# A change to a kernel

A Trainium2 kernel in raw Bass. Each change is traced through the code before it is run; then its result is given, and at the end why.

## The inputs

From the reference program:

~~~python
D_MODEL = 1024
BATCH = 1
SEQ = 128
DEPTH = 1
DEC_BATCH = 1
DEC_SEQ = 128
PAST_LEN = 128
GRID_W = 64
D_S5 = 768
S5_H = 16
N_S5_GROUPS = D_S5 // S5_H
S5_STATE = 64
D_FNET = D_MODEL - D_S5
N_FNET_GROUPS = 4
FNET_GW = D_FNET // N_FNET_GROUPS
N_EXPERTS = 32
TOP_K = 4
D_FF = D_MODEL
SWIGLU_LIMIT = 7.0
SWIGLU_ALPHA = 1.702
RMS_EPS = 1e-6
DT_MIN = 1e-3
DT_MAX = 1e-1
POS_TEMP = 10000.0
kernel_name = 'hymba_s5_fnet_moe_diffusion_step'
_drawn_inputs = setup_inputs
def setup_inputs(seed: int = 0) -> dict:
    key = jax.random.key(seed)
    ks = jax.random.split(key, 32)
    f32 = jnp.float32
    def nrm(k, shape, scale):
        return scale * jax.random.normal(k, shape, f32)
    G, P, H, E, D = N_S5_GROUPS, S5_STATE, S5_H, N_EXPERTS, D_MODEL
    lam_im = jnp.broadcast_to(jnp.pi * jnp.arange(P, dtype=f32), (DEPTH, 2, G, P)) + nrm(ks[7], (DEPTH, 2, G, P), 0.01)
    return {
        'x_prompt': nrm(ks[0], (BATCH, SEQ, D), 1.0),
        'x_sample': nrm(ks[1], (DEC_BATCH, DEC_SEQ, D), 1.0),
        'c': nrm(ks[2], (DEC_BATCH, D), 1.0),
        'state_s5_re': nrm(ks[3], (DEC_BATCH, DEPTH, 2, G, P), 0.3),
        'state_s5_im': nrm(ks[4], (DEC_BATCH, DEPTH, 2, G, P), 0.3),
        'c_ctx': nrm(ks[5], (D,), 1.0),
        'w_ada': nrm(ks[6], (DEPTH, D, 6 * D), D ** -0.5),
        'b_ada': nrm(ks[8], (DEPTH, 6 * D), 0.01),
        'norm1_g': 1.0 + nrm(ks[9], (DEPTH, D), 0.02),
        'w_in': nrm(ks[10], (DEPTH, D, D), D ** -0.5),
        's5_lam_re': -0.5 + nrm(ks[11], (DEPTH, 2, G, P), 0.01),
        's5_lam_im': lam_im,
        's5_log_dt': jax.random.uniform(ks[12], (DEPTH, 2, G), f32, math.log(DT_MIN), math.log(DT_MAX)),
        's5_b_re': nrm(ks[13], (DEPTH, 2, G, P, H), (2 * H) ** -0.5),
        's5_b_im': nrm(ks[14], (DEPTH, 2, G, P, H), (2 * H) ** -0.5),
        's5_c_re': nrm(ks[15], (DEPTH, 2, G, H, P), (2 * P) ** -0.5),
        's5_c_im': nrm(ks[16], (DEPTH, 2, G, H, P), (2 * P) ** -0.5),
        's5_d': nrm(ks[17], (DEPTH, D_S5), 1.0),
        's5_w_glu': nrm(ks[18], (DEPTH, D_S5, D_S5), D_S5 ** -0.5),
        'w_fnet': nrm(ks[19], (DEPTH, N_FNET_GROUPS, FNET_GW, FNET_GW), FNET_GW ** -0.5),
        'w_out': nrm(ks[20], (DEPTH, D, D), D ** -0.5),
        'norm2_g': 1.0 + nrm(ks[21], (DEPTH, D), 0.02),
        'w_router': nrm(ks[22], (DEPTH, D, E), D ** -0.5),
        'b_router': nrm(ks[23], (DEPTH, E), 0.01),
        'w_gate': nrm(ks[24], (DEPTH, E, D, D_FF), D ** -0.5),
        'b_gate': nrm(ks[25], (DEPTH, E, D_FF), 0.01),
        'w_up': nrm(ks[26], (DEPTH, E, D, D_FF), D ** -0.5),
        'b_up': nrm(ks[27], (DEPTH, E, D_FF), 0.01),
        'w_down': nrm(ks[28], (DEPTH, E, D_FF, D), D_FF ** -0.5),
        'b_down': nrm(ks[29], (DEPTH, E, D), 0.01),
        'norm_f_g': 1.0 + nrm(ks[30], (D,), 0.02),
    }
def setup_inputs(seed=0):
    import zlib
    import numpy as np
    out = dict(_drawn_inputs(seed))
    spreads = {}
    factors = {'s5_lam_re': 3.835,
     'b_router': 3.139,
     'b_gate': 8.0,
     'b_up': 8.0,
     'b_down': 8.0,
     'norm_f_g': 2.764}
    for name, (base, spread) in spreads.items():
        noise = np.random.default_rng([zlib.crc32(name.encode()), seed]).standard_normal(out[name].shape)
        drawn = base * np.exp(spread * noise) if base else spread * noise
        out[name] = __import__('jax').numpy.asarray(drawn.astype(out[name].dtype))
    for name, factor in factors.items():
        out[name] = (out[name] * factor).astype(out[name].dtype)
    return out
~~~

## The kernel

This version passes the check below. Parts that the changes do not touch are left out, as marked.

~~~python
import math
from contextlib import ExitStack
import numpy as np
import concourse.bass as bass
from concourse import mybir
F32 = mybir.dt.float32
BF16 = mybir.dt.bfloat16
I32 = mybir.dt.int32
ALU = mybir.AluOpType
ACT = mybir.ActivationFunctionType
AX = mybir.AxisListType
P = 128
D = 1024
L = 128
KD = D // P
CH = 4
NC = L // CH
G = 48
NP = G // 2
HS = 16
ST = 64
DS5 = G * HS
NCT = DS5 // P
TC = 2 * NC
# ... lines 25 to 28 left out
HALF = 512
QU = D // 4
MODW = 256
# ... lines 32 to 37 left out
NSLOT = 12
SCRATCH = 1024
_C = {}
# ... lines 41 to 46 left out
def constant_tile(w_fnet):
# ... lines 48 to 52 left out
    ssel = np.zeros((P, P))
# ... lines 54 to 92 left out
def laid_out(x):
# ... lines 94 to 112 left out
    return [("constants", constant_tile(x['w_fnet'])), ("positions", position_table()),
            ("tokens", token_rows(x['x_prompt'][0], x['x_sample'][0])), ("params", params), ("b", bt), ("c", ct),
            ("rows", rows), ("skip", skip.reshape(2, HS, NP * HS)), ("w_ada", w_ada), ("w_in5", by_partition(x['w_in'][0][:, :DS5], KD)),
            ("w_inf", by_partition(x['w_in'][0][:, DS5:], KD)),
            ("w_glu", by_partition(w_glu, NCT)), ("w_out", by_partition(w_out, KD)),
            ("biases", np.tile(biases, (3, 1))), ("w_router", by_partition(x['w_router'][0], KD)),
            ("b_router", x['b_router']), ("w_gate", x['w_gate']), ("w_up", x['w_up']), ("w_down", down),
            ("norm_f_g", np.tile(x['norm_f_g'], (P, 1)))]
def build(nc, cst_d, pos_d, x_d, params_d, b_d, c_d, rows_d, skip_d, w_ada, w_in5, w_inf, w_glu, w_out, biases, w_router,
          b_router, w_gate, w_up, w_down, norm_f_g, y_prompt, y_sample, new_re, new_im):
    ctx = ExitStack()
    with ctx:
        BASE = 128 + SCRATCH
        SLOT = 4 * D * 4
        RING = BASE
        A_OFF = RING + 3 * SLOT
        B_OFF = A_OFF + 25344
        C_OFF = B_OFF + 24576
        W_OFF = C_OFF + 24576
        D_OFF = W_OFF + 18432
        U_OFF = D_OFF + 30720
        X_OFF = RING + 11 * SLOT
        HT_OFF = X_OFF + 8192
        F_OFF = RING + NSLOT * SLOT
        def at(name, off, shape, dt=F32):
            n = int(np.prod(shape[1:])) * (2 if dt == BF16 else 4)
            assert off + n <= 229344, name
            return nc.alloc_sbuf_tensor_at(name, shape, dt, offset=off)
        ring = [at(f"ring{i}", RING + i * SLOT, [P, 4, D]) for i in range(NSLOT)]
# ... lines 142 to 147 stand in the diff
        pos = at("pos", B_OFF + 12288, [P, 2, D])
        h_tok = at("h_tok", B_OFF + 12288, [P, 2, D])
        uc = at("uc", B_OFF + 12288, [64, G, CH, HS])
        KK = at("KK", B_OFF, [P, 5, NP, HS])
        ufT = at("ufT", B_OFF + 7680, [P, 2, 2, L])
        Zs = at("Zs", B_OFF + 9728, [P, 2, 2, 256])
        braw = at("braw", B_OFF, [96, 3, D])
# ... lines 155 to 159 left out
        w5 = at("w5", RING, [P, KD, DS5])
        wfn = at("wfn", RING + KD * DS5 * 4, [P, KD, D - DS5])
        rb = at("rb", RING, [P, 3, D])
        h_mid = at("h_mid", RING + 12288, [P, D])
        bb = at("bb", W_OFF, [P, 2, G, 3, HS])
        wglu = at("wglu", W_OFF, [P, NCT, DS5])
        ca = at("ca", D_OFF, [P, 2, 5, G, HS])
        wout = at("wout", RING + SLOT, [P, KD, D])
        U = at("U", U_OFF, [P, NP, TC])
        scan_p = at("scan_p", U_OFF + 6144, [P, 2, 2 * G])
        x_tok = at("x_tok", X_OFF, [P, 2, D])
        sc = at("sc", HT_OFF, [P, 16, G])
        Ap = at("Ap", HT_OFF + 3072, [P, 2, 5, G])
        P4 = at("P4", HT_OFF + 4992, [P, 2, CH, G])
        hT = at("hT", HT_OFF, [P, KD, 256])
        ycT = at("ycT", HT_OFF, [P, KD, 256])
        PT = at("PT", F_OFF, [P, 256])
        Fj = at("Fj", F_OFF + 1024, [P, 2, CH, G])
        Aj = at("Aj", F_OFF + 2560, [P, 2, CH, G])
# ... lines 179 to 184 stand in the diff
        CO = F_OFF + 8192 + 6144
        cst = at("cst", CO, [P, CW])
        CB = CO + _C["triu"][0] * 4
        otmp = at("otmp", CO + _C["ccbd"][0] * 4, [P, HALF])
        selT = at("selT", CB, [P, 2 * P])
        Xs = at("Xs", CB + 1024, [P, QU])
# ... lines 191 to 194 left out
        MD = CO + CW * 4
        mod = at("mod", MD, [P, 6 * MODW])
# ... lines 197 to 202 left out
        modT2 = at("modT2", CB + 1536, [P, 2, KD, 2])
# ... lines 204 to 206 left out
        wrs = at("wrs", MD, [P, KD, 2, NE])
        GA = MD + 6 * MODW * 4
        fso = at("fso", GA + 1856, [G, 2, P])
        gains = at("gains", GA, [P, 2, MODW])
# ... lines 211 to 227 left out
        wrt = at("wrt", GA + 3584 + 224, [P, KD, NE])
# ... lines 229 to 232 left out
        gfs = at("gfs", RING + HOME[0][0][0] * SLOT, [P, D])
        yo = at("yo", RING + SLOT, [P, 2, D])
        sq_end = at("sq_end", RING + SLOT + 8192, [P, 4, HALF])
        def C(name, rows=slice(None)):
            a, b = _C[name]
            return cst[rows, a:b]
        ps = ctx.enter_context(nc.psum_tensor("ps", [P, 8, HALF], F32))
        mods_dram = nc.dram_tensor("mod_rows_kept", [2, 3, D], F32, kind="Internal").ap()
        S = {}
        def sem(name):
            if name not in S:
                S[name] = ctx.enter_context(nc.semaphore(name))
# ... lines 245 to 252 stand in the diff
        for n_, k_ in STAGES:
            first[n_] = len(bank_of)
            for i_ in range(k_ if isinstance(k_, int) else len(k_)):
                b_ = len(bank_of) % NB if isinstance(k_, int) else k_[i_]
                bank_of.append(b_)
                turn_of.append(uses[b_])
                uses[b_] += 1
        bank_full = sem("bank_full")
        bank_drained = [sem(f"bank_drained{b}") for b in range(8)]
        def bank(stage, i=0):
            return ps[:, bank_of[first[stage] + i], :]
        def claim(pe, stage, i=0):
            n = first[stage] + i
            if turn_of[n]:
                pe.wait_ge(bank_drained[bank_of[n]], turn_of[n])
            return bank(stage, i)
        def filled(eng, stage, i=0):
            eng.wait_ge(bank_full, first[stage] + i + 1)
            return bank(stage, i)
        def drained(ins, stage, i=0):
            ins.then_inc(bank_drained[bank_of[first[stage] + i]], 1)
        def emptied(eng, stage, i=0):
            n = first[stage] + i
            eng.wait_ge(bank_drained[bank_of[n]], turn_of[n] + 1)
        OUT = [[ps[:, dq, tau * QU:(tau + 1) * QU] for dq in range(4)] for tau in range(2)]
        def out_half(h):
# ... lines 279 to 296 stand in the diff
        def mod_bank(j):
            b, col = ((5, 0), (7, 0), (6, 0), (6, 1), (7, 0), (5, 0))[j]
            return ps[:, b, col * MODW:(col + 1) * MODW]
        block = ctx.enter_context(nc.Block())
        def tok_rows(j, s):
            b = (j % 2) * 64 + s * 32
            return slice(b, b + 32), j // 2
# ... lines 304 to 316 left out
        def tile_of(turn, m, k):
            a, b = HOME[turn][m]
            return (ring[a] if k < 4 else ring[b])[:, k % 4] if apart(turn, m) else pairs[a][:, k]
        def whole(w):
            return w.rearrange("(p k) c -> p (k c)", k=KD)
# ... lines 322 to 330 left out
        def _(sp):
            def load(dst, src, s):
                sp.dma_start(dst, src).then_inc(sem(s), 16)
            def early(unit):
                h, turn = early_home[unit], early_turn[unit]
                if turn:
                    sp.wait_ge(early_used[h], turn)
                sp.dma_start(early_tile(unit)[:, :, :].rearrange("p k c -> p (k c)"), w_ada[unit[0], unit[1]])\
                    .then_inc(early_in[h], 16)
            load(PT[:, :], params_d, "params_in")
            load(cst[:, :], cst_d, "cst_in")
            load(x_tok[:, :, :].rearrange("p t d -> p (t d)"), x_d, "x_in")
            sp.wait_ge(sem("cleared"), 1)
            for j in range(2):
                load(pos[64 * j + 32:64 * j + 64, :, :].rearrange("p t d -> p (t d)"), pos_d[j], "pos_in")
            early((1, 0))
            early((1, 1))
            load(Bt[:, :, :, :].rearrange("p r g h -> p (r g h)"), b_d, "b_in")
            sp.wait_ge(sem("cleared"), 4)
# ... lines 350 to 360 stand in the diff
                load(skip[r0:r0 + 16, :, :].rearrange("p k h -> p (k h)"), skip_d[g2], "skip_in")
            load(wrt[:, :, :].rearrange("p k e -> p (k e)"), w_router, "route_in")
            sp.wait_ge(early_used[SPARE], 1)
# ... lines 364 to 370 stand in the diff
            for unit in ((4, 1), (5, 0), (5, 1)):
                early(unit)
            sp.wait_ge(sem("KK_ready"), 4)
            for jj in range(CH):
                lags(sp, 1, jj, 0, jj, 1, 5 - jj, "T_in")
# ... lines 376 to 379 left out
            load(wglu[:, :, :].rearrange("p k c -> p (k c)"), w_glu, "wglu_in")
            sp.wait_ge(bank_full, first["yf"] + 1)
            load(brt[:, :], b_router, "route_in")
            sp.wait_ge(sem("T_in"), 16 * N_T)
            sp.wait_ge(sem("T_half_in"), 16 * N_T)
            load(braw[:, :, :].rearrange("p n d -> p (n d)"), biases, "braw_in")
            for i in (1, 2):
                sp.wait_ge(early_used[i], seen[i])
            load(wout[:, :, :].rearrange("p k c -> p (k c)"), w_out, "wout_in")
# ... lines 389 to 393 left out
            def load_half(w, turn, b):
                sp.dma_start(ring[HOME[turn][2][b]][:, :, :].rearrange("p k c -> p (k c)"), half(w, b))\
# ... lines 396 to 401 left out
            sp.wait_ge(early_used[0], seen[0])
# ... lines 403 to 406 left out
            sp.wait_ge(bank_full, first["y"] + 3)
            prefetch(0, 0)
            sp.wait_ge(sem("bias_ready"), 1)
            sp.wait_ge(bank_full, first["zT"] + 3)
# ... lines 411 to 414 left out
            sp.wait_ge(bank_full, first["o3"] + 1)
# ... lines 416 to 419 left out
            sp.wait_ge(bank_full, first["lg1"] + 1)
# ... lines 421 to 464 left out
        def loc_out(copy, b, i, d):
            kb, r, g2 = i // 4, i // 2 % 2, i % 2
            at0, rows = g2 * G + 16 * kb, slice(64 * d, 64 * d + 64)
            chunks = b[rows].rearrange("p (c x) -> p c x", x=16)
            return copy(SL[rows, 1:NC + 1, r, at0:at0 + 16], chunks[:, ::-1, :] if d else chunks)
        def uc_out(copy, b, tau, n, jj):
            return copy(uc[:, 24 * n:24 * n + 24, 2 * tau + jj, :],
                        b[64 * jj:64 * jj + 64, 0:384].rearrange("p (g h) -> p g h", h=HS))
        def zt_out(copy, b, kb):
            return copy(zT[:, 2 * kb:2 * kb + 2, :].rearrange("p g (j x) -> p j g x", j=CH),
                        b.rearrange("p (j g x) -> p j g x", j=CH, g=2))
        def one_stream(a, s):
            return a.rearrange("p (a s c) -> p a s c", s=2, c=NC)[:, :, s, :]
        def state_rows(copy, t, d):
            rows = slice(64 * d, 64 * d + 64)
            chunks = slice(NC - 1 - t, NC - 5 - t if t < NC - 4 else None, -1) if d else slice(t, t + 4)
            return copy(SC[rows, :, :, :, :].rearrange("p r g k (s c) -> p (r g k s) c", c=NC)[:, :, chunks],
                        SL[rows, t:t + 4, :, :].rearrange("p t r x -> p (r x) t"))
        @block.gpsimd
        def _(pool):
            pool.memset(pos[:, :, :], 0.0).then_inc(sem("cleared"), 1)
# ... lines 486 to 493 stand in the diff
            for g2 in range(2):
                r0 = 64 * g2 + 32
                pool.tensor_tensor(KK[r0:r0 + 16, 0, :, :], KK[r0:r0 + 16, 0, :, :], skip[r0:r0 + 16, :, :], ALU.add)\
                    .then_inc(sem("skip_added"), 1)
            for jj in range(CH):
# ... lines 499 to 504 left out
            pool.tensor_tensor(mod[:, 4 * MODW:5 * MODW], mod[:, 4 * MODW:5 * MODW], gains[:, 1, :], ALU.mult)\
                .then_inc(sem("gs2_ready"), 1)
            pool.wait_ge(sem("mT_ready"), 1)
            for s in range(2):
                pool.tensor_tensor(wrs[:, :, s, :], wrt[:, :, :], modT2[:, 1, :, s].unsqueeze(2).broadcast_to([P, KD, NE]),
                                   ALU.mult).then_inc(sem("wrs_ready"), 1)
            pool.wait_ge(sem("rb_in"), 16 * 4)
            for tau in range(2):
                if tau:
                    pool.wait_ge(sem("h2_ready"), 2)
                    for b_ in range(2):
                        h = slice(b_ * HALF, (b_ + 1) * HALF)
# ... lines 517 to 521 left out
                for b_ in range(2):
                    pool.wait_ge(sem("hr_ready"), 2 if tau == 0 else 3 + b_)
                    h = slice(b_ * HALF, (b_ + 1) * HALF)
                    natural = lambda a: a.rearrange("p (r kk k) -> p r kk k", kk=4, k=2)
                    by_k = h2[:, tau, :].rearrange("p (kk r k) -> p r kk k", kk=4, k=2)[:, 64 * b_:64 * b_ + 64]
                    pool.tensor_tensor(by_k, natural(h_mid[:, h]), natural(rb[:, 1, h]), ALU.add)\
# ... lines 528 to 532 left out
        def _(pe):
            ident = C("ident")
# ... lines 535 to 537 left out
            def full(ins):
                ins.then_inc(bank_full, 1)
            def mod_half(j, b_):
                out = mod_bank(j)
                w = early_wait(pe, (j, b_))
                for k in range(4):
# ... lines 544 to 555 stand in the diff
                for q in range(4):
                    ins = pe.matmul(out[32 * q:32 * q + 32, :], ident[:, 32 * q:32 * q + 32], mod[:, j * MODW:(j + 1) * MODW],
                                    start=False, stop=True, skip_group_check=True)
                ins.then_inc(sem("mod_filled"), 1)
            def gt_bank(r, stage, i, at):
                b = claim(pe, stage, i)
                for n in range(4):
                    k = 4 * at + n
                    ins = tr(b[:, n * P:(n + 1) * P], gm[:, r, 2 * k:2 * k + 2, :, :].rearrange("p g j h -> p (g j h)"))
                full(ins)
            def turn_rows(b, j):
                for k in range(2):
                    c0 = j * MODW + k * P
                    ins = tr(b[:, k * P:(k + 1) * P], mod[:, c0:c0 + P])
                return ins
            pe.wait_ge(sem("cst_in"), 16)
            b = claim(pe, "m12")
            for t in range(2):
                wf = C("wfbd")[:, t * P:(t + 1) * P]
                pe.matmul(b[:, t * 256:t * 256 + P], C("ccbd"), wf, start=True, stop=True)
                ins = pe.matmul(b[:, t * 256 + P:(t + 1) * 256], C("nscbd"), wf, start=True, stop=True)
            full(ins)
            pe.wait_ge(sem("cs_ready"), 1)
            mod_half(1, 0)
            mod_half(1, 1)
            pe.wait_ge(sem("h_ready"), 2)
            for i in range(4):
                b = claim(pe, "hT", i)
                for k in range(2):
                    for tau in range(2):
# ... lines 586 to 619 stand in the diff
                b = claim(pe, "U", i)
                for n in range(8):
# ... lines 622 to 627 stand in the diff
            for kb in range(3):
                for r in range(2):
                    banks = [claim(pe, "loc", 4 * kb + 2 * r + g2) for g2 in range(2)]
                    for n in range(8):
                        k = 8 * kb + n
                        for g2 in range(2):
                            rows = slice(64 * g2, 64 * g2 + 64)
                            o = banks[g2].rearrange("p (c n s) -> p n s c", n=8, s=2)
                            ins = pe.matmul(o[:, n], GT[rows, r, k, :], U[rows, k, :].rearrange("p (s c) -> p s c", c=NC),
                                            start=True, stop=True)
                            if n == 7:
                                full(ins)
            mod_half(2, 1)
            mod_half(3, 0)
            pe.wait_ge(sem("wfn_in"), 16)
            b = claim(pe, "uf")
            for t in range(2):
                for k in range(KD):
                    ins = pe.matmul(b[:, t * 256:(t + 1) * 256], wfn[:, k, t * P:(t + 1) * P], hT[:, k, :],
                                    start=(k == 0), stop=(k == KD - 1))
            full(ins)
            mod_half(3, 1)
# ... lines 650 to 652 left out
            m12 = cst[:, _C["ccbd"][0]:_C["ccbd"][0] + 512]
# ... lines 654 to 710 left out
            turn_rows(ps[:, 7, 256:512], 4).then_inc(sem("mT_full"), 1)
# ... lines 712 to 721 left out
            pe.matmul(ps[0:2, 6, 0:NE], C("ones", slice(0, 1))[:, 0:2], brt[:, :], start=False, stop=True,
                      skip_group_check=True).then_inc(sem("lgr_full"), 1)
# ... lines 724 to 798 left out
            def gather(r):
                pe.wait_ge(sem("sel_ready"), r + 1)
                for tau in range(2):
                    for dq in range(4):
                        ins = pe.matmul(pX[32 * dq:32 * dq + 32, :], sel[:, tau, :],
                                        h2[:, tau, dq * QU:(dq + 1) * QU], start=(tau == 0), stop=(tau == 1),
                                        skip_group_check=True)
# ... lines 806 to 836 left out
            def expert_round(R, pair, turn, last=False, bound=None):
# ... lines 838 to 873 left out
                for k in range(KD):
# ... lines 875 to 878 left out
                    for dq in range(4):
                        ins = pe.matmul(pY[32 * dq:32 * dq + 32, :], actT[:, k % 2, (k // 2) * 32:(k // 2) * 32 + 32],
                                        tile_of(turn, 2, k)[:, dq * QU:(dq + 1) * QU], start=False, stop=(k == KD - 1),
                                        skip_group_check=True)
                    if k % 4 == 3:
                        ins.then_inc(unit_used[2 + k // 4], 1)
            for bb_ in range(8):
                if uses[bb_]:
                    pe.wait_ge(bank_drained[bb_], uses[bb_])
# ... lines 888 to 906 left out
        def _(act):
            def copy_signal(dst, src, stage, i, s):
                drained(act.copy(dst, src), stage, i)
                emptied(act, stage, i)
                act.sem_inc(sem(s), 1)
# ... lines 912 to 918 left out
            act.wait_ge(sem("pos_added"), 1)
            for tau in range(2):
                act.activation(h_tok[:, tau, :], x_tok[:, tau, :], ACT.Square, scale=D ** -0.5, accum_out=ss[:, tau:tau + 1])\
                    .then_inc(sem("ss_ready"), 1)
            act.wait_ge(sem("ss_ready"), 2)
            act.activation(ss[:, 4:6], ss[:, 0:2], ACT.Sqrt, bias=EPS).then_inc(sem("rms_ready"), 1)
            act.wait_ge(sem("powers"), 1)
            act.copy(P4[0:64, :, :, :], Ap[0:64, :, 3::-1, :]).then_inc(sem("P4_ready"), 1)
            act.copy(P4[64:128, :, :, :], Ap[64:128, :, 0:4, :]).then_inc(sem("P4_ready"), 1)
            act.wait_ge(sem("rs_ready"), 1)
# ... lines 929 to 934 stand in the diff
                return a.rearrange("p (k g) -> p g k", g=2).unsqueeze(3).broadcast_to([P, 2, NP, 2])
            def a4(x, r):
                return a4c[:, x, r, :].rearrange("p (g k s) -> p g k s", g=2, s=2)
            act.copy(a4(0, 0), per_stream(Ap[:, 0, 4, :])).then_inc(sem("tables_laid"), 1)
            act.copy(a4(0, 1), per_stream(Ap[:, 0, 4, :])).then_inc(sem("tables_laid"), 1)
            act.copy(a4(1, 0), per_stream(Ap[:, 1, 4, :])).then_inc(sem("tables_laid"), 1)
            act.mul(a4(1, 1), per_stream(Ap[:, 1, 4, :]), -1.0).then_inc(sem("tables_laid"), 1)
            def gt_out(r, stage, i, at):
                b = filled(act, stage, i)
                drained(act.copy(GT[:, r, 4 * at:4 * at + 4, :], b.rearrange("p (k x) -> p k x", x=P)), stage, i)
# ... lines 945 to 984 stand in the diff
                copy_signal(U[:, 8 * i:8 * i + 8, :], b.rearrange("p (k x) -> p k x", x=TC), "U", i, "U_ready")
            for i in range(12):
                loc_out(act.copy, filled(act, "loc", i), i, 0).then_inc(sem("loc_ready_act"), 1)
            def mod_sum(j):
                act.wait_ge(sem("mod_filled"), max(j, 3) + 1)
                act.activation(mod[:, j * MODW:(j + 1) * MODW], mod_bank(j), ACT.Identity, bias=1.0 if j == 4 else 0.0)\
                    .then_inc(sem("mod_sums"), 1)
            act.wait_ge(sem("ca_ready"), 1)
            b = filled(act, "uf")
            for t in range(2):
                ins = act.copy(ufT[:, t, :, :].rearrange("p s (j c) -> p s j c", c=NC),
                               b[:, t * 256:(t + 1) * 256].rearrange("p (j s c) -> p s j c", s=2, c=NC))
            drained(ins, "uf")
            emptied(act, "uf")
            act.sem_inc(sem("ufT_ready"), 1)
            def lay_states(t, halves=(0, 1)):
                act.wait_ge(sem("state"), t + 3)
                for d in halves:
                    state_rows(act.copy, t, d).then_inc(sem("states_laid"), 1)
            lay_states(0)
            for s in range(2):
                b = filled(act, "Z", s)
                copy_signal(Zs[:, s, :, :], b.rearrange("p (t x) -> p t x", x=256), "Z", s, "Zs_ready")
            for i in range(4):
                b = filled(act, "K", i)
                copy_signal(KK[:, :, 6 * i:6 * i + 6, :].rearrange("p m k h -> p k m h"),
                            b[:, 0:480].rearrange("p (k m h) -> p k m h", m=5, h=HS), "K", i, "KK_ready")
# ... lines 1012 to 1024 left out
            for kb in range(3):
                b = filled(act, "y", kb)
                drained(act.activation(Zg[:, kb, :, :].rearrange("p j (k h) -> p k j h", h=HS),
# ... lines 1028 to 1039 left out
            for kb in range(3):
                b = filled(act, "zT", kb)
                drained(zt_out(act.copy, b, kb), "zT", kb)
                emptied(act, "zT", kb)
                act.sem_inc(sem("zT_ready"), 1)
            act.copy(lgr[:, NE:NE + 2], C("eye", slice(0, 2))[:, 0:2]).then_inc(sem("lgr_ready"), 1)
            act.wait_ge(sem("lgr_full"), 1)
            act.copy(lgr[:, 0:NE], ps[0:2, 6, 0:NE]).then_inc(sem("lgr_ready"), 1)
            for i in range(3):
                if i == 2:
                    act.wait_ge(sem("lgc_full"), 1)
                    act.copy(lgc[:, :], ps[:, 6, 256:256 + NE + 2]).then_inc(sem("lgc_ready"), 1)
                b = filled(act, "glu", i)
                drained(act.activation(ycT[:, 2 * i:2 * i + 2, :], b.rearrange("p (t x) -> p t x", x=256), ACT.Sigmoid),
# ... lines 1054 to 1058 left out
            act.copy(gate2[0][:, :], b[:, 0:QU]).then_inc(sem("gate2_ready"), 1)
            drained(act.copy(gate2[1][:, :], b[:, QU:2 * QU]), "g2")
# ... lines 1061 to 1069 left out
            def norm2(tau):
# ... lines 1071 to 1074 left out
                act.activation(ss[:, 4 + tau:5 + tau], ss[:, tau:tau + 1], ACT.Sqrt, bias=EPS).then_inc(sem("rms_ready"), 1)
            def scale_row(tau):
                act.wait_ge(sem("rs_ready"), tau + 2)
                for b_ in range(2):
                    h = slice(b_ * HALF, (b_ + 1) * HALF)
                    act.wait_ge(sem("hg_ready"), 1 if tau == 0 else 2 + b_)
                    act.mul(h_mid[:, h], h_mid[:, h], ss[:, 6 + tau:7 + tau]).then_inc(sem("hr_ready"), 1)
# ... lines 1082 to 1089 left out
            for dq in range(4):
                act.wait_ge(bank_drained[dq], uses[dq])
# ... lines 1092 to 1095 left out
            def empty_x(r):
                act.wait_ge(sem("gathered"), r + 1)
                act.copy(Xs[:, :], pX).then_inc(sem("Xs_ready"), 1)
            empty_x(0)
            act.wait_ge(sem("X_turned"), 1)
            act.copy(XT[:, :, :], pT.rearrange("p (n x) -> p n x", x=P)).then_inc(sem("XT_ready"), 1)
            act.wait_ge(sem("tables"), 1)
            total = act.value_load(tbl[0:1, 2 * NRT + NE:2 * NRT + NE + 1], min_val=NE, max_val=NR)
            with act.Fori(0, total) as R:
                act.wait_ge(sem("gcl_ready"), R + 1)
                act.activation(sgm[:, :], gcl[:, :], ACT.Sigmoid, scale=1.702).then_inc(sem("sgm_ready"), 1)
# ... lines 1107 to 1113 left out
            for tau in range(2):
                for h in range(2):
                    if h or tau:
                        act.wait_ge(sem("xg_ready"), 2 * tau + h)
                    act.activation(sq_end[:, 2 * tau + h, :].rearrange("p (q c) -> p q c", q=2), out_half(h)[:, :, tau, :], ACT.Square,
                                   scale=D ** -0.5, accum_out=rsm[:, tau, h:h + 1]).then_inc(sem("ss_ready"), 1)
                act.wait_ge(sem("ms_ready"), tau + 1)
                act.activation(ss[:, 4 + tau:5 + tau], ss[:, tau:tau + 1], ACT.Sqrt, bias=EPS).then_inc(sem("rms_ready"), 1)
# ... lines 1122 to 1127 left out
        def _(dve):
            n_ = [0]
            def link(ins):
                n_[0] += 1
                ins.then_inc(sem("dve_chain"), 1)
                dve.wait_ge(sem("dve_chain"), n_[0])
# ... lines 1134 to 1154 left out
            dve.wait_ge(sem("cleared"), 2)
# ... lines 1156 to 1169 left out
            def cmul(ore, oim, ar, ai, br, bi, t):
# ... lines 1171 to 1175 left out
                tt(oim, oim, t, ALU.add)
            dve.wait_ge(sem("x_in"), 16)
            dve.wait_ge(sem("pos_in"), 32)
            tt(x_tok[:, :, :], x_tok[:, :, :], pos[:, :, :], ALU.add)
            dve.sem_inc(sem("pos_added"), 1)
# ... lines 1181 to 1184 left out
            link(dve.tensor_scalar(v(12), A(0, 1), -1.0, None, ALU.add))
# ... lines 1186 to 1190 left out
            tt(v(13), v(13), v(5), ALU.add)
            tt(v(13), v(13), v(10), ALU.mult)
            tt(v(14), A(1, 1), v(0), ALU.mult)
            tt(v(5), v(12), li, ALU.mult)
            tt(v(14), v(14), v(5), ALU.subtract)
            tt(v(14), v(14), v(10), ALU.mult)
# ... lines 1197 to 1234 stand in the diff
            dve.sem_inc(sem("gm_ready"), 1)
            dve.wait_ge(sem("c_in"), 32)
            dve.wait_ge(sem("tables_laid"), 6)
            four = [P, CH, G, HS]
            ar, ai = (Aj[:, r, :, :].unsqueeze(3).broadcast_to(four) for r in range(2))
# ... lines 1240 to 1256 left out
            for i in range(12):
                link(loc_out(dve.tensor_copy, filled(dve, "loc", i), i, 1))
                dve.wait_ge(sem("loc_ready_act"), i + 1)
                dve.sem_inc(bank_drained[bank_of[first["loc"] + i]], 1)
            def both(step):
                return SL[:, step, :, :]
            for step in range(NC):
# ... lines 1264 to 1266 left out
                dve.tensor_tensor(both(step + 1), both(step + 1), scan_p[:, :, :], ALU.add).then_inc(sem("state"), 1)
# ... lines 1268 to 1284 left out
            def residual(tau, dh, stage, i=0):
# ... lines 1286 to 1288 left out
                dve.sem_inc(bank_drained[bank_of[first[stage] + i]], 1)
# ... lines 1290 to 1296 left out
            def logits(tau):
# ... lines 1298 to 1302 left out
                dve.sem_inc(bank_drained[bank_of[first[f"lg{tau}"]]], 1)
# ... lines 1304 to 1321 left out
            dve.sem_inc(bank_drained[bank_of[first["xT2"]]], 1)
# ... lines 1323 to 1340 left out
            dve.sem_inc(bank_drained[bank_of[first["rk"]]], 1)
# ... lines 1342 to 1347 left out
            dve.sem_inc(bank_drained[bank_of[first["cu"]]], 1)
# ... lines 1349 to 1360 left out
            dve.sem_inc(bank_drained[bank_of[first["tb"]]], 1)
# ... lines 1362 to 1382 left out
            with dve.Fori(0, total) as R:
# ... lines 1384 to 1408 left out
                dve.scalar_tensor_tensor(out=g2x[:, :], in0=gate2[1][:, :], scalar=slot_s[:, 1:2], in1=g2x[:, :],
                                         op0=ALU.mult, op1=ALU.add).then_inc(sem("g2x_ready"), 1)
# ... lines 1411 to 1415 left out
            def with_gain(tau, h):
                cols = slice(h * HALF, (h + 1) * HALF)
                dve.tensor_tensor(yo[:, tau, cols].rearrange("p (q c) -> p q c", q=2), out_half(h)[:, :, tau, :],
                                  gfs[:, cols].rearrange("p (q c) -> p q c", q=2), ALU.mult).then_inc(sem("xg_ready"), 1)
# ... lines 1420 to 1454 left out
~~~

## The check

Each version is built for the chip and then run in the instruction-level simulator with its race detector on. The run must end, and the outputs must be finite and agree with the reference within bounds. A version can fail by a data race, a semaphore race, a deadlock, NaN or inf, wrong values, a read of memory that it has not written, or a refusal by the build. The simulator fills memory that was never written with NaN and refuses most reads of bytes that still belong to an earlier tile.

## Change 1, to the kernel above

~~~diff
--- before.py
+++ after.py
@@ -142,6 +142,7 @@
         HOME = (((9, 10), (5, 6), (3, 4)), ((7, 8), (1, 2), (11, 0)))
         pairs = {a: at(f"pair{a}", RING + a * SLOT, [P, KD, D]) for a in (1, 3, 5, 7, 9)}
         spare = at("spare", D_OFF, [P, 4, D])
+        spare_w = at("spare_w", W_OFF, [P, 4, D])
         gm = at("gm", A_OFF, [P, 2, G, CH, HS])
         SL = at("SL", A_OFF, [P, NC + 1, 2, 2 * G])
         prod = at("prod", B_OFF, [P, G, CH, HS])
@@ -179,6 +180,8 @@
         a4c = at("a4c", F_OFF + 4096, [P, 2, 2, 2 * G])
         scan_w = at("scan_w", F_OFF + 5632, [P, 2, 2, 2 * G])
         modT1 = at("modT1", F_OFF, [P, 2, KD, 2])
+        shift_cols = at("shift_cols", F_OFF + 64, [P, 48])
+        shift_u = at("shift_u", U_OFF, [P, 384])
         h2 = at("h2", F_OFF, [P, 2, D])
         Bt = at("Bt", F_OFF + 8192, [P, 2, G, HS])
         bias3 = at("bias3", F_OFF + 8192, [96, 3, D], BF16)
@@ -245,8 +248,9 @@
             return S[name]
         N_T = 10
         NB = 5
-        STAGES = (("m12", 1), ("hT", 4), ("gt0", (6, 0)), ("m1T", (7,)), ("u0", (0, 1)), ("gt0b", (2, 3, 4, 5)), ("gt1", 6),
-                  ("u1", 2), ("U", 3), ("loc", 12), ("uf", 1), ("Z", 2), ("K", 4), ("yf", 1), ("y", 3), ("fin", 1),
+        STAGES = (("m12", (0,)), ("hT", (1, 2, 3, 4)), ("m1T", (7,)), ("gt0a", (2, 3)), ("m1Tb", (7,)), ("gt0b", (4, 6)), ("su", (5,)),
+                  ("gt0c", (2, 3)), ("u0", (0, 1)), ("u1a", (4,)), ("gt1", (2, 3, 6, 2, 3, 6)), ("u1b", (5,)), ("U", 3),
+                  ("loc", 12), ("uf", 1), ("Z", 2), ("K", 4), ("yf", 1), ("y", 3), ("fin", 1),
                   ("zT", 3), ("glu", (2, 3, 4)), ("g2", (7,)), ("o", (0, 1, 2)), ("xT0", (5, 6)), ("lg0", (4,)), ("xT1", (5,)),
                   ("o3", (3,)), ("xT2", (6,)), ("lg1", (7,)), ("rk", (5,)), ("cu", (7,)), ("tb", (4,)))
         first, bank_of, turn_of, uses = {}, [], [], [0] * 8
@@ -279,18 +283,18 @@
             return ps[:, 2 * h:2 * h + 2, :].rearrange("p q (t c) -> p q t c", t=2)
         pG, pU, pX, pY = (ps[:, b, 0:QU] for b in (4, 5, 6, 7))
         pA, pS, pT = (ps[:, b, QU:2 * QU] for b in (4, 5, 6))
-        SPARE = 3
-        EARLY = (((1, 0), 0), ((1, 1), 1), ((0, 0), 2), ((0, 1), SPARE), ((2, 0), 2), ((2, 1), 0), ((3, 0), 2), ((3, 1), 0),
+        SPARE, SPARE_W = 3, 4
+        EARLY = (((1, 0), 2), ((1, 1), SPARE), ((0, 0), SPARE_W), ((0, 1), 2), ((2, 0), 2), ((2, 1), 0), ((3, 0), 2), ((3, 1), 0),
                  ((4, 0), 2), ((4, 1), 1), ((5, 0), 0), ((5, 1), 2))
-        early_home, early_turn, seen = {}, {}, [0] * 4
+        early_home, early_turn, seen = {}, {}, [0] * 5
         for u_, h_ in EARLY:
             early_home[u_], early_turn[u_] = h_, seen[h_]
             seen[h_] += 1
-        early_in = [sem(f"early_in{i}") for i in range(4)]
-        early_used = [sem(f"early_used{i}") for i in range(4)]
+        early_in = [sem(f"early_in{i}") for i in range(5)]
+        early_used = [sem(f"early_used{i}") for i in range(5)]
         def early_tile(unit):
             h = early_home[unit]
-            return spare if h == SPARE else ring[h]
+            return spare if h == SPARE else spare_w if h == SPARE_W else ring[h]
         def early_wait(eng, unit):
             eng.wait_ge(early_in[early_home[unit]], 16 * (early_turn[unit] + 1))
             return early_tile(unit)
@@ -350,11 +354,10 @@
             for s in range(2):
                 load(mod[s:P:32, :], rows_d[:, 0:6 * MODW], "rows_in")
                 load(gains[s:P:32, :, :].rearrange("q n i -> q (n i)"), rows_d[:, 6 * MODW:8 * MODW], "rows_in")
+            for h in range(2):
+                load(w5[:, 4 * h:4 * h + 4, :].rearrange("p k c -> p (k c)"), w_in5[:, 4 * h * DS5:4 * (h + 1) * DS5], f"w5_in{h}")
             early((0, 0))
             early((0, 1))
-            for h in range(2):
-                sp.wait_ge(early_used[h], 1)
-                load(w5[:, 4 * h:4 * h + 4, :].rearrange("p k c -> p (k c)"), w_in5[:, 4 * h * DS5:4 * (h + 1) * DS5], f"w5_in{h}")
             load(wfn[:, :, :].rearrange("p k c -> p (k c)"), w_inf, "wfn_in")
             for g2 in range(2):
                 r0 = 64 * g2 + 32
@@ -364,7 +367,7 @@
             for r in range(2):
                 load(ca[:, r, 0, :, :].rearrange("p g h -> p (g h)"), c_d[:, r * G * HS:(r + 1) * G * HS], "c_in")
             early((2, 0))
-            sp.wait_ge(bank_full, first["u1"] + 2)
+            sp.wait_ge(bank_full, first["u1b"] + 1)
             for unit in ((2, 1), (3, 0), (3, 1), (4, 0)):
                 early(unit)
             sp.wait_ge(bank_full, first["uf"] + 1)
@@ -486,8 +489,7 @@
             pool.memset(cs[:, :], 0.0).then_inc(sem("cleared"), 1)
             pool.memset(mod[:, :], 0.0).then_inc(sem("cleared"), 1)
             pool.memset(gains[:, :, :], 0.0).then_inc(sem("cleared"), 1)
-            pool.wait_ge(sem("pos_added"), 1)
-            pool.wait_ge(sem("Fj_ready"), 1)
+            pool.wait_ge(early_used[SPARE_W], 1)
             pool.memset(bb[:, :, :, :, :], 0.0).then_inc(sem("cleared"), 1)
             pool.wait_ge(sem("skip_in"), 32)
             pool.wait_ge(sem("KK_ready"), 4)
@@ -544,12 +546,12 @@
                     kk = 4 * b_ + k
                     for q in range(4):
                         ins = pe.matmul(out[32 * q:32 * q + 32, :], cs[:, 2 * kk:2 * kk + 32],
-                                        w[:, k, q * MODW:(q + 1) * MODW], start=(kk == 0), stop=(kk == 7 and j < 2),
+                                        w[:, k, q * MODW:(q + 1) * MODW], start=(kk == 0), stop=(kk == 7 and j == 1),
                                         skip_group_check=True)
                 ins.then_inc(early_used[early_home[j, b_]], 1)
                 if b_ == 0:
                     return
-                if j < 2:
+                if j == 1:
                     pe.wait_ge(early_used[early_home[j, b_]], early_turn[j, b_] + 1)
                     pe.sem_inc(sem("mod_filled"), 1)
                     return
@@ -586,34 +588,51 @@
                         ins = tr(b[:, k * 256 + tau * P:k * 256 + (tau + 1) * P],
                                  h_tok[:, tau, (2 * i + k) * P:(2 * i + k + 1) * P])
                 full(ins)
+            pe.wait_ge(sem("mod_rows"), 1)
+            b = claim(pe, "m1T")
+            full(turn_rows(b[:, 0:256], 1))
+            def project(n, tau, b, ready):
+                for k in range(KD):
+                    if tau == 0:
+                        if n == 0 and k % 4 == 0:
+                            pe.wait_ge(sem(f"w5_in{k // 4}"), 16)
+                        pe.wait_ge(sem(ready), 2 * k + 2)
+                    ins = pe.matmul(b[:, 0:384], hT[:, k, tau * P:(tau + 1) * P], w5[:, k, n * 384:(n + 1) * 384],
+                                    start=(k == 0), stop=(n == 1 and k == KD - 1), skip_group_check=True)
+                return ins
+            u0 = [claim(pe, "u0", tau) for tau in range(2)]
+            project(0, 0, u0[0], "hT_scaled")
             mod_half(0, 0)
+            project(0, 1, u0[1], "hT_scaled")
+            pe.wait_ge(sem("rows_in"), 16 * 4)
             mod_half(0, 1)
             pe.wait_ge(sem("gm_ready"), 1)
             for i in range(2):
-                gt_bank(0, "gt0", i, i)
-            pe.wait_ge(sem("mod_rows"), 2)
-            b = claim(pe, "m1T")
-            turn_rows(b[:, 0:256], 1)
-            full(turn_rows(b[:, 256:512], 0))
-            def project(n):
-                for tau in range(2):
-                    b = claim(pe, f"u{n}", tau)
-                    for k in range(KD):
-                        if n == 0 and tau == 0:
-                            if k % 4 == 0:
-                                pe.wait_ge(sem(f"w5_in{k // 4}"), 16)
-                            pe.wait_ge((sem("hT_act"), sem("hT_dve"))[k // 2 % 2], 2 * (k % 2 + 1) + 4 * (k // 4))
-                        ins = pe.matmul(b[:, 0:384], hT[:, k, tau * P:(tau + 1) * P], w5[:, k, n * 384:(n + 1) * 384],
-                                        start=(k == 0), stop=(k == KD - 1))
-                    full(ins)
-            project(0)
-            for i in range(4):
+                gt_bank(0, "gt0a", i, i)
+            pe.wait_ge(sem("shift_row"), 1)
+            b = claim(pe, "m1Tb")
+            full(turn_rows(b[:, 0:256], 0))
+            for i in range(2):
                 gt_bank(0, "gt0b", i, 2 + i)
+            b = claim(pe, "su")
+            pe.wait_ge(sem("shift_turned"), 1)
+            for kk in range(2):
+                for q in range(4):
+                    k = 2 * q + kk
+                    ins = pe.matmul(b[32 * q:32 * q + 32, 0:384], shift_cols[:, 2 * k:2 * k + 32], w5[:, k, 0:384],
+                                    start=(kk == 0), stop=(kk == 1), skip_group_check=True)
+            full(ins)
+            for i in range(2):
+                gt_bank(0, "gt0c", i, 4 + i)
+            pe.wait_ge(sem("shift_u_ready"), 1)
+            for tau in range(2):
+                full(pe.matmul(u0[tau][:, 0:384], C("ssel"), shift_u[:, :], start=False, stop=True, skip_group_check=True))
+            full(project(1, 0, claim(pe, "u1a"), "hT_shifted"))
             pe.wait_ge(sem("gm_ready"), 2)
             for i in range(6):
                 gt_bank(1, "gt1", i, i)
-            project(1)
-            pe.wait_ge(bank_drained[6], 1)
+            full(project(1, 1, claim(pe, "u1b"), "hT_shifted"))
+            emptied(pe, "gt1", 5)
             mod_half(2, 0)
             pe.wait_ge(sem("uc_ready"), 8)
             for i in range(3):
@@ -622,6 +641,8 @@
                     k = 8 * i + n
                     ins = tr(b[:, n * 64:(n + 1) * 64], uc[:, 2 * k:2 * k + 2, :, :].rearrange("p g j h -> p (g j h)"))
                 full(ins)
+            pe.wait_ge(bank_drained[6], 1)
+            mod_half(2, 0)
             pe.wait_ge(sem("U_ready"), 3)
             pe.wait_ge(sem("GT_ready"), 12)
             pe.wait_ge(sem("bb_ready"), 1)
@@ -929,6 +950,18 @@
             for tau in range(2):
                 act.mul(h_tok[:, tau, :], x_tok[:, tau, :], ss[:, 6 + tau:7 + tau]).then_inc(sem("h_ready"), 1)
             copy_signal(cst[:, _C["ccbd"][0]:_C["ccbd"][0] + 512], filled(act, "m12"), "m12", 0, "m12_ready")
+            def turned(stage, j):
+                b = filled(act, stage)[:, 0:256].rearrange("p (k q r) -> p k q r", k=2, q=4)
+                drained(act.copy(modT1[:, j, :, :].rearrange("p (q k) s -> p k q s", k=2), b[:, :, :, 0:2]), stage)
+                emptied(act, stage)
+            turned("m1T", 0)
+            for k in range(KD):
+                b = filled(act, "hT", k // 2)[:, (k % 2) * 256:(k % 2 + 1) * 256]
+                for s in range(2):
+                    act.mul(one_stream(hT[:, k, :], s), one_stream(b, s), modT1[:, 0, k, s:s + 1]).then_inc(sem("hT_scaled"), 1)
+                if k % 2 == 1:
+                    act.wait_ge(sem("hT_scaled"), 2 * k + 2)
+                    act.sem_inc(bank_drained[bank_of[first["hT"] + k // 2]], 1)
             act.copy(Aj[0:64, :, :, :], Ap[0:64, :, 1:5, :]).then_inc(sem("tables_laid"), 1)
             act.copy(Aj[64:128, :, :, :], Ap[64:128, :, 4:0:-1, :]).then_inc(sem("tables_laid"), 1)
             def per_stream(a):
@@ -945,40 +978,53 @@
                 emptied(act, stage, i)
                 act.sem_inc(sem("GT_ready"), 1)
             act.wait_ge(sem("tables_laid"), 6)
-            for i in range(2):
-                gt_out(0, "gt0", i, i)
-            act.wait_ge(sem("modT1_ready"), 2)
-            for k in (0, 1, 4, 5):
-                b = filled(act, "hT", k // 2)[:, (k % 2) * 256:(k % 2 + 1) * 256]
+            act.wait_ge(sem("cleared"), 5)
+            act.wait_ge(sem("gm_ready"), 1)
+            fwd, bwd = slice(0, 64), slice(64, 128)
+            for x in (0, 2):
+                act.copy(bb[fwd, 0, :, x, :], gm[fwd, 0, :, 3, :]).then_inc(sem("bb_laid"), 1)
+            for x in (1, 2):
+                act.copy(bb[bwd, 0, :, x, :], gm[bwd, 0, :, 0, :]).then_inc(sem("bb_laid"), 1)
+            def shift_columns(k):
                 for s in range(2):
-                    act.activation(one_stream(hT[:, k, :], s), one_stream(b, s), ACT.Identity, scale=modT1[:, 0, k, s:s + 1],
-                                   bias=modT1[:, 1, k, s:s + 1]).then_inc(sem("hT_act"), 1)
-                if k % 2 == 1:
-                    act.wait_ge(sem("hT_act"), 4 * (k // 4 + 1))
-                    act.sem_inc(bank_drained[bank_of[first["hT"] + k // 2]], 1)
-            def uc_halves(n):
-                for tau in range(2):
-                    b = filled(act, f"u{n}", tau)
-                    uc_out(act.copy, b, tau, n, 0).then_inc(sem("uc_ready"), 1)
-                    drained(uc_out(act.copy, b, tau, n, 1), f"u{n}", tau)
-                    emptied(act, f"u{n}", tau)
-                    act.sem_inc(sem("uc_ready"), 1)
-            uc_halves(0)
-            for i in range(4):
-                gt_out(0, "gt0b", i, 2 + i)
+                    x = one_stream(hT[:, k, :], s)
+                    act.activation(x, x, ACT.Identity, bias=modT1[:, 1, k, s:s + 1]).then_inc(sem("hT_shifted"), 1)
+            act.wait_ge(sem("mod_filled"), 2)
+            act.copy(mod[:, 0:MODW], mod_bank(0)).then_inc(sem("shift_row"), 1)
+            gt_out(0, "gt0a", 0, 0)
+            turned("m1Tb", 1)
+            act.sem_inc(sem("shift_turned"), 1)
+            gt_out(0, "gt0a", 1, 1)
+            shift_columns(0)
+            gt_out(0, "gt0b", 0, 2)
+            copy_signal(shift_u[:, :], filled(act, "su")[:, 0:384], "su", 0, "shift_u_ready")
+            gt_out(0, "gt0b", 1, 3)
+            for k in (1, 2):
+                shift_columns(k)
+            gt_out(0, "gt0c", 0, 4)
+            for k in (3, 4):
+                shift_columns(k)
+            gt_out(0, "gt0c", 1, 5)
+            for k in (5, 6, 7):
+                shift_columns(k)
+            def uc_halves(n, tau, stage, i):
+                b = filled(act, stage, i)
+                uc_out(act.copy, b, tau, n, 0).then_inc(sem("uc_ready"), 1)
+                drained(uc_out(act.copy, b, tau, n, 1), stage, i)
+                emptied(act, stage, i)
+                act.sem_inc(sem("uc_ready"), 1)
+            uc_halves(0, 0, "u0", 0)
+            uc_halves(0, 1, "u0", 1)
+            uc_halves(1, 0, "u1a", 0)
             for i in range(6):
                 gt_out(1, "gt1", i, i)
-            act.wait_ge(sem("cleared"), 5)
             act.wait_ge(sem("gm_ready"), 2)
-            fwd, bwd = slice(0, 64), slice(64, 128)
-            act.copy(bb[fwd, :, :, 0, :], gm[fwd, :, :, 3, :]).then_inc(sem("bb_laid"), 1)
-            act.copy(bb[bwd, :, :, 1, :], gm[bwd, :, :, 0, :]).then_inc(sem("bb_laid"), 1)
-            act.copy(bb[fwd, 0, :, 2, :], gm[fwd, 0, :, 3, :]).then_inc(sem("bb_laid"), 1)
-            act.copy(bb[bwd, 0, :, 2, :], gm[bwd, 0, :, 0, :]).then_inc(sem("bb_laid"), 1)
+            act.copy(bb[fwd, 1, :, 0, :], gm[fwd, 1, :, 3, :]).then_inc(sem("bb_laid"), 1)
+            act.copy(bb[bwd, 1, :, 1, :], gm[bwd, 1, :, 0, :]).then_inc(sem("bb_laid"), 1)
             act.mul(bb[fwd, 1, :, 2, :], gm[fwd, 1, :, 3, :], -1.0).then_inc(sem("bb_laid"), 1)
             act.mul(bb[bwd, 1, :, 2, :], gm[bwd, 1, :, 0, :], -1.0).then_inc(sem("bb_laid"), 1)
-            uc_halves(1)
-            act.wait_ge(sem("bb_laid"), 6)
+            uc_halves(1, 1, "u1b", 0)
+            act.wait_ge(sem("bb_laid"), 8)
             act.sem_inc(sem("bb_ready"), 1)
             for i in range(3):
                 b = filled(act, "U", i)
@@ -1197,38 +1243,22 @@
             dve.wait_ge(sem("P4_ready"), 2)
             bc = lambda a: a.unsqueeze(1).broadcast_to([P, CH, G])
             cmul(Fj[:, 0], Fj[:, 1], bc(v(13)), bc(v(14)), P4[:, 0], P4[:, 1], sc[:, 5:9, :])
-            dve.sem_inc(sem("Fj_ready"), 1)
             dve.wait_ge(sem("b_in"), 16)
             wr, wi = (Fj[:, r, :, :].rearrange("p j g -> p g j").unsqueeze(3).broadcast_to([P, G, CH, HS]) for r in range(2))
             br, bi = (Bt[:, r, :, :].unsqueeze(2).broadcast_to([P, G, CH, HS]) for r in range(2))
             def mod_rows(j, gain=None):
-                dve.wait_ge(sem("mod_filled"), (2, 1)[j])
+                dve.wait_ge(sem("mod_filled"), 1)
                 m = mod[:, j * MODW:(j + 1) * MODW]
                 tt(m, mod_bank(j), m, ALU.add)
                 if gain is not None:
                     link(dve.scalar_tensor_tensor(out=m, in0=m, scalar=1.0, in1=gains[:, gain, :], op0=ALU.add, op1=ALU.mult))
                 dve.sem_inc(sem("mod_rows"), 1)
+            dve.wait_ge(sem("rows_in"), 16 * 4)
+            mod_rows(1, 0)
             tt(gm[:, 0], wr, br, ALU.mult)
             tt(prod[:, :, :, :], wi, bi, ALU.mult)
-            dve.wait_ge(sem("rows_in"), 16 * 4)
-            mod_rows(1, 0)
             tt(gm[:, 0], gm[:, 0], prod[:, :, :, :], ALU.subtract)
             dve.sem_inc(sem("gm_ready"), 1)
-            mod_rows(0)
-            m1T = filled(dve, "m1T").rearrange("p (j k q r) -> p j k q r", j=2, k=2, q=4)
-            for j in range(2):
-                link(dve.tensor_copy(modT1[:, j, :, :].rearrange("p (q k) s -> p k q s", k=2), m1T[:, j, :, :, 0:2]))
-                dve.sem_inc(sem("modT1_ready"), 1)
-            dve.sem_inc(bank_drained[bank_of[first["m1T"]]], 1)
-            dve.wait_ge(sem("tables_laid"), 6)
-            for k in (2, 3, 6, 7):
-                b = filled(dve, "hT", k // 2)[:, (k % 2) * 256:(k % 2 + 1) * 256]
-                for s in range(2):
-                    dve.tensor_scalar(one_stream(hT[:, k, :], s), one_stream(b, s), modT1[:, 0, k, s:s + 1],
-                                      modT1[:, 1, k, s:s + 1], ALU.mult, ALU.add).then_inc(sem("hT_dve"), 1)
-                if k % 2 == 1:
-                    dve.wait_ge(sem("hT_dve"), 4 * (k // 4 + 1))
-                    dve.sem_inc(bank_drained[bank_of[first["hT"] + k // 2]], 1)
             tt(gm[:, 1], wr, bi, ALU.mult)
             tt(prod[:, :, :, :], wi, br, ALU.mult)
             tt(gm[:, 1], gm[:, 1], prod[:, :, :, :], ALU.add)
~~~

### Trace

1. The hunks in order.
   - `spare_w` is added at W_OFF, `shift_cols` at F_OFF+64 and `shift_u` at U_OFF.
   - STAGES is reordered, with `m1Tb`, `su`, `u1a` and `u1b` as new stages.
   - EARLY is rehomed: homes 2, SPARE and SPARE_W for the first three units, then home 2 for (0,1). There are five semaphore pairs.
   - SP loads `w5` without waits and waits on `u1b` instead of `u1`.
   - Pool's `bb` memset waits for `early_used[SPARE_W]`.
   - `mod_half(0, .)` now takes the identity-matmul path.
   - PE gets a new `project`, the shift matmuls, `emptied(pe, "gt1", 5)`, and a second `mod_half(2, 0)` after the U stage.
   - ACT scales `hT` early, lays part of `bb` early and adds the shift in place.
   - DVE loses `mod_rows(0)`, the `modT1` copy and its `hT` share.

2. Space and ownership of the new tensors. SLOT is 16384. `w5` (24576 bytes) and `wfn` (8192) fill ring slots 0 and 1 exactly. Units (1,0) and (0,1) use slot 2, bytes 32768 to 49152 above RING, so the unguarded `w5` loads meet no early tile. `spare_w` is 16384 bytes inside the 18432 of `bb`. Pool's memset waits for `early_used[4]` at 1, which PE raises after reading (0,0). This place closes.

3. Does `shift_cols` read unwritten bytes? Columns 0 to 15 are `modT1[:, 1]`, written by ACT in `turned("m1Tb", 1)`. With k=7 the read reaches column 45, so it goes past `modT1` into bytes up to F_OFF+248. `load(PT[:, :], params_d, ...)` wrote those bytes. The extra columns land in output rows other than 32q and 32q+1. The definition of `ssel` is left out, so its zeros are not checked. No read of unwritten memory is shown here.

4. Bank order. PE fills m12, hT, m1T, gt0a, m1Tb, gt0b, su, gt0c, u0, u1a, gt1, u1b, U, which matches STAGES. The `u0` claims take banks 0 and 1 at turn 1, after m12 and hT 0 drain. Bank 5 holds `mod_bank(0)` until ACT's copy raises `shift_row`, and PE waits for `shift_row` before `su`. Bank 7 is rewritten for `m1T` after `mod_rows` reaches 1. `emptied(pe, "gt1", 5)` covers bank 6 before `mod_bank(2)`. No cycle appears in these waits.

5. In-place shift against PE's reads. ACT's `shift_columns(0)` follows `turned("m1Tb", 1)`, which waits for a fill issued after both first projections. The Trainium skill's TensorE page says matmuls start and complete in program order, so those reads have ended. `project(1, 0)` waits for `hT_shifted` at 2k+2, that is 2 up to 16. This closes.

6. ACT's early `hT` writes against `Ap`. `hT` is at HT_OFF with 8192 bytes, and slice k covers bytes 1024k to 1024k+1023. `Ap` is at HT_OFF+3072 with 2·5·48·4 = 1920 bytes, ending at 4992. Slices 3 and 4 therefore cover it. The new loop of `act.mul(one_stream(hT[:, k, :], s), ...)` stands before `act.copy(Aj[0:64, ...], Ap[0:64, :, 1:5, :])` and the four `a4` copies. At k=7 ACT waits for `hT_scaled` at 16, so every write has landed. Those copies then read scaled activations in place of powers of the state matrix. The removed ACT block stood after the wait `tables_laid` at 6, and the removed DVE block had its own wait for 6. This is an ordered overwrite, so it is a value fault that follows on every schedule and shows in the outputs or as growth in the scan.

7. Home 2's turns. In EARLY: (1,0) turn 0, (0,1) turn 1, (2,0) turn 2, (3,0) turn 3, (4,0) turn 4, (5,1) turn 5. Each `mod_half` ends with one increment of `early_used[2]`. After (1,0) it is 1, after (0,1) it is 2, and after the first `mod_half(2, 0)` it is 3.

8. Is `mod_half(2, 0)` really issued twice? The PE hunk keeps the context line `mod_half(2, 0)` before `pe.wait_ge(sem("uc_ready"), 8)`. The next hunk adds `pe.wait_ge(bank_drained[6], 1)` and `mod_half(2, 0)` after the three U fills. Nothing removes the first call, so there are two.

9. SP during this time. After `bank_full` reaches first["u1b"]+1 it issues (2,1) into slot 0 at turn 0, with no wait. For (3,0) it runs `sp.wait_ge(early_used[2], 3)`, met by the first call alone, and starts a 2 MiB write of slot 2.

10. PE during this time. After the first call it waits for `uc_ready` at 8, transposes 24 tiles, then enters the second call. `early_wait` asks `early_in[2]` for 16·3 = 48, already met by unit (2,0). The added wait on `bank_drained[6]` at 1 was met long before. PE then reads `ring[2]` as the moving operand while nothing orders that read against the DMA for (3,0). Does any wait on SP close this? The only wait for slot 2 is the value 3, already reached. Nothing closes it.

11. The same increment shifts the later turns. The second call raises `early_used[2]` to 4, so SP's wait for (4,0) is met before `mod_half(3, 0)` has read slot 2. Another unordered write can fall on (3,0)'s data. The later waits for `seen[2]` = 6 are also reached one use early.

12. PSUM for the duplicate call. It restarts bank 6 columns 0 to 255 with `start=(kk == 0)`, and U uses only round-robin banks 0 to 4. The bank adds no separate conflict.

13. Weighing. Two faults follow on every schedule: the `Ap` overwrite of step 6 gives wrong tables, visible only when results are compared or the scan grows. The slot 2 conflict of steps 9 and 10 is met before the local projections and the scan, and has no ordering edge under any timing. The race detector should stop the run there first.

Verdict before the run: it fails with a data race (chance of passing: 2 in 100).

### Result

The version read memory that it had not written, or went out of bounds.

~~~text
RuntimeError: Attempt to read data for sbuf tensor Ap_95 (id: 52) accessed memory that's potentially conflicting with
  - hT_97 (line 140, 
~~~

## Trying a fix

Step 6 found this: the refused read is of `Ap_95`, and the bytes now belong to `hT_97`, here at line 140; the message is cut after that. The same slip elsewhere: `shift_cols` reads bytes written through `modT1` and `PT`. Step 8's duplicate call is removed too.

~~~diff
--- before.py
+++ after.py
@@ -180,6 +180,6 @@
         a4c = at("a4c", F_OFF + 4096, [P, 2, 2, 2 * G])
         scan_w = at("scan_w", F_OFF + 5632, [P, 2, 2, 2 * G])
-        modT1 = at("modT1", F_OFF, [P, 2, KD, 2])
-        shift_cols = at("shift_cols", F_OFF + 64, [P, 48])
+        modT1 = at("modT1", F_OFF, [P, 4, KD, 2])
+        shift_cols = modT1[:, 1:4, :, :].rearrange("p j k s -> p (j k s)")
         shift_u = at("shift_u", U_OFF, [P, 384])
         h2 = at("h2", F_OFF, [P, 2, D])
@@ -642,6 +642,4 @@
                     ins = tr(b[:, n * 64:(n + 1) * 64], uc[:, 2 * k:2 * k + 2, :, :].rearrange("p g j h -> p (g j h)"))
                 full(ins)
-            pe.wait_ge(bank_drained[6], 1)
-            mod_half(2, 0)
             pe.wait_ge(sem("U_ready"), 3)
             pe.wait_ge(sem("GT_ready"), 12)
@@ -951,16 +949,4 @@
                 act.mul(h_tok[:, tau, :], x_tok[:, tau, :], ss[:, 6 + tau:7 + tau]).then_inc(sem("h_ready"), 1)
             copy_signal(cst[:, _C["ccbd"][0]:_C["ccbd"][0] + 512], filled(act, "m12"), "m12", 0, "m12_ready")
-            def turned(stage, j):
-                b = filled(act, stage)[:, 0:256].rearrange("p (k q r) -> p k q r", k=2, q=4)
-                drained(act.copy(modT1[:, j, :, :].rearrange("p (q k) s -> p k q s", k=2), b[:, :, :, 0:2]), stage)
-                emptied(act, stage)
-            turned("m1T", 0)
-            for k in range(KD):
-                b = filled(act, "hT", k // 2)[:, (k % 2) * 256:(k % 2 + 1) * 256]
-                for s in range(2):
-                    act.mul(one_stream(hT[:, k, :], s), one_stream(b, s), modT1[:, 0, k, s:s + 1]).then_inc(sem("hT_scaled"), 1)
-                if k % 2 == 1:
-                    act.wait_ge(sem("hT_scaled"), 2 * k + 2)
-                    act.sem_inc(bank_drained[bank_of[first["hT"] + k // 2]], 1)
             act.copy(Aj[0:64, :, :, :], Ap[0:64, :, 1:5, :]).then_inc(sem("tables_laid"), 1)
             act.copy(Aj[64:128, :, :, :], Ap[64:128, :, 4:0:-1, :]).then_inc(sem("tables_laid"), 1)
@@ -979,4 +965,16 @@
                 act.sem_inc(sem("GT_ready"), 1)
             act.wait_ge(sem("tables_laid"), 6)
+            def turned(stage, j):
+                b = filled(act, stage)[:, 0:256].rearrange("p (k q r) -> p k q r", k=2, q=4)
+                drained(act.copy(modT1[:, j, :, :].rearrange("p (q k) s -> p k q s", k=2), b[:, :, :, 0:2]), stage)
+                emptied(act, stage)
+            turned("m1T", 0)
+            for k in range(KD):
+                b = filled(act, "hT", k // 2)[:, (k % 2) * 256:(k % 2 + 1) * 256]
+                for s in range(2):
+                    act.mul(one_stream(hT[:, k, :], s), one_stream(b, s), modT1[:, 0, k, s:s + 1]).then_inc(sem("hT_scaled"), 1)
+                if k % 2 == 1:
+                    act.wait_ge(sem("hT_scaled"), 2 * k + 2)
+                    act.sem_inc(bank_drained[bank_of[first["hT"] + k // 2]], 1)
             act.wait_ge(sem("cleared"), 5)
             act.wait_ge(sem("gm_ready"), 1)
@@ -1255,4 +1253,5 @@
                 dve.sem_inc(sem("mod_rows"), 1)
             dve.wait_ge(sem("rows_in"), 16 * 4)
+            link(dve.memset(modT1[:, 2:4, :, :], 0.0))
             mod_rows(1, 0)
             tt(gm[:, 0], wr, br, ALU.mult)
~~~

All six table copies end before ACT scales `hT`. `shift_cols` becomes a view of a 256-byte `modT1` whose tail DVE clears after its last printed use of `PT` and before `mod_rows`. Home 2 regains one use per unit. The main risks are a left-out tensor sharing W_OFF with `spare_w`, whose older waits the change dropped, and the left-out layout of `ssel`. Chance of passing: 66 in 100.

The patched version passed the check.

The patched version passed; it was not run on a chip. The patch cures the fault: `Ap` is read before `hT` overwrites it. It gives up scaling `hT` ahead of the table copies. No run tested the other hunks alone, so neither the `shift_cols` refusal nor the slot 2 race is proven. The forecast's "its last printed use of `PT`" cannot be checked: no printed DVE line names `PT`, so that order rests on left-out lines.

## Why change 1 failed

The deciding rule is the check's: most reads of bytes that now belong to another tensor are refused, ACT's copies of `Ap` here among them, even where the overwrite is ordered before the read. Before the change every write of `hT` stood behind `tables_laid` at 6, so the table reads had completed first.

A chip would be harmed as well. By the addresses in the code, `Aj` and `a4c` would take scaled activations in place of the state powers, whatever the timing. That outcome was not run.

The trace in hindsight. Step 6 had the cause and the right bytes. It then called it "an ordered overwrite, so it is a value fault", although the check refuses this read of bytes that another tensor now holds, as the message shows. Step 13 repeated this as "visible only when results are compared". It put the race first without comparing times. PE's second `mod_half(2, 0)` follows `u1b`, which needs `hT_shifted`, and ACT raises that only after its `Ap` copies.

Step 3 closed too early. `shift_cols[:, 2 * k:2 * k + 32]` reaches column 45, but ACT writes only the first 16 columns, through `modT1`. Nothing printed in the failing version writes the others under either name, and `PT` owned them before. By the same rule that read would likely be refused as well (not run). The patched version makes `shift_cols` a view of a larger `modT1` and clears its tail on DVE.

The duplicate call of steps 8 to 11 was real in the printed code. Its race was not run. The patched version keeps one call, the one after `emptied(pe, "gt1", 5)`. The dropped one waited for `bank_drained[6]` at 1, which counts only the first of bank 6's three early uses.

To carry over. When a write to an overlaid tensor moves earlier on an engine, lay its bytes over each tensor sharing them and list the reads of those tensors, on that engine or another, that can still come after it. Under this checker most such ordered stale reads are refused at the read, before any output is compared.
